# A change to a kernel

A Trainium2 kernel in Tile for eight cores. Each change is traced through the code before it is run; then its result is given, and at the end why.

## The inputs

From the reference program:

~~~python
D_MODEL = 1024
BATCH = 1
SEQ = 512
DEPTH = 1
D_MIX = D_MODEL
D_HGRN = D_MIX // 2
HGRN_HEAD_DIM = 128
HGRN_HEADS = D_HGRN // HGRN_HEAD_DIM
HGRN_CHUNK = 64
D_ATTN = D_MIX - D_HGRN
ATTN_HEAD_DIM = 64
ATTN_HEADS = D_ATTN // ATTN_HEAD_DIM
DILATED_PATTERNS = ((128, 1), (512, 4), (2048, 16))
D_IN_PROJ = 4 * D_HGRN + 3 * D_ATTN
N_EXPERTS = 32
TOP_K = 4
D_EXPERT = D_MODEL
SWIGLU_ALPHA = 1.702
SWIGLU_LIMIT = 7.0
MOE_BLOCK = 128
NORM_EPS = 1e-6
kernel_name = 'hymba_hgrn2_dilated_moe_block'
_drawn_inputs = setup_float32
def setup_float32(seed: int = 0) -> dict:
    key = jax.random.key(0)
    ks = jax.random.split(key, 16)
    f32 = jnp.float32
    nrm = lambda k, shape, scale: jax.random.normal(k, shape, f32) * scale
    return {
        'x': jax.random.normal(ks[0], (BATCH, SEQ, D_MODEL), f32),
        'norm1_g': 1.0 + nrm(ks[1], (DEPTH, D_MODEL), 0.02),
        'w_in': nrm(ks[2], (DEPTH, D_MODEL, D_IN_PROJ), D_MODEL ** -0.5),
        'hgrn_lb_logits': nrm(ks[3], (DEPTH + 1, D_HGRN), 0.5),
        'hgrn_norm_g': 1.0 + nrm(ks[4], (DEPTH, D_HGRN), 0.02),
        'attn_norm_g': 1.0 + nrm(ks[5], (DEPTH, D_ATTN), 0.02),
        'w_out': nrm(ks[6], (DEPTH, D_MIX, D_MODEL), D_MIX ** -0.5),
        'norm2_g': 1.0 + nrm(ks[7], (DEPTH, D_MODEL), 0.02),
        'router_w': nrm(ks[8], (DEPTH, D_MODEL, N_EXPERTS), D_MODEL ** -0.5),
        'router_b': nrm(ks[9], (DEPTH, N_EXPERTS), 0.01),
        'w_up': nrm(ks[10], (DEPTH, N_EXPERTS, D_MODEL, 2 * D_EXPERT), D_MODEL ** -0.5),
        'b_up': nrm(ks[11], (DEPTH, N_EXPERTS, 2 * D_EXPERT), 0.01),
        'w_down': nrm(ks[12], (DEPTH, N_EXPERTS, D_EXPERT, D_MODEL), D_EXPERT ** -0.5),
        'b_down': nrm(ks[13], (DEPTH, N_EXPERTS, D_MODEL), 0.01),
        'final_norm_g': 1.0 + nrm(ks[14], (D_MODEL,), 0.02),
    }
def setup_float32(seed=0):
    import zlib
    import numpy as np
    out = dict(_drawn_inputs(seed))
    spreads = {}
    factors = {'hgrn_norm_g': 3.163, 'b_up': 8.0, 'b_down': 8.0, 'final_norm_g': 2.872}
    for name, (base, spread) in spreads.items():
        noise = np.random.default_rng([zlib.crc32(name.encode()), seed]).standard_normal(out[name].shape)
        drawn = base * np.exp(spread * noise) if base else spread * noise
        out[name] = __import__('jax').numpy.asarray(drawn.astype(out[name].dtype))
    for name, factor in factors.items():
        out[name] = (out[name] * factor).astype(out[name].dtype)
    return out
def setup_inputs():
    return {k: jnp.asarray(v).astype(jnp.bfloat16) for k, v in setup_float32(0).items()}
~~~

## The kernel

This version passes the check below.

~~~python
import numpy as np
import ml_dtypes
import concourse.bass as bass
import concourse.tile as tile
from concourse import mybir
F32 = mybir.dt.float32
BF16 = mybir.dt.bfloat16
F16 = mybir.dt.float16
U8 = mybir.dt.uint8
I32 = mybir.dt.int32
ALU = mybir.AluOpType
ACTF = mybir.ActivationFunctionType
AX = mybir.AxisListType
NP_BF16 = ml_dtypes.bfloat16
EPS = 1e-6
CAP = 64
LOG_FLOOR = float(np.exp(-10.0))
P = 128
GROUPS = [list(range(8))]
def input_shard_spec():
    s8 = ("core_a", "core_b", "hbm")
    return {
        "w_up": (None, s8, None, None),
        "b_up": (None, s8, None),
        "w_down": (None, s8, None, None),
    }
def _consts():
    q = np.arange(P)[:, None]
    k = np.arange(P)[None, :]
    def mult(off):
        d = q - k + off
        c = ((d >= 0) & (d <= 128)).astype(np.uint8)
        c += (d >= 0) & (d % 4 == 0)
        c += (d >= 0) & (d % 16 == 0)
        return c
    codes = np.concatenate([mult(256), mult(128), mult(0)], axis=1)
    ustrict = (q < k).astype(NP_BF16)
    iota1 = np.tile(np.where(np.arange(P) < CAP, np.arange(1, P + 1), -9984)[None, :], (P, 1)).astype(NP_BF16)
    ident = np.eye(P).astype(NP_BF16)
    return np.concatenate([ident, ustrict, iota1], axis=1), codes
def kernel(tc, ins, outs):
    nc = tc.nc
    out = outs[0]
    V, S, G, T, SP = nc.vector, nc.scalar, nc.gpsimd, nc.tensor, nc.sync
    cb_np, cc_np = _consts()
    cb_d = nc.inline_tensor(cb_np, name="cb")
    cc_d = nc.inline_tensor(cc_np, name="cc")
    x_d = ins["x"][0]
    w_in_d = ins["w_in"][0]
    pid = nc.partition_id()
    import contextlib
    with contextlib.ExitStack() as es, nc.allow_non_contiguous_dma("small strided loads"), nc.allow_low_precision("16-bit pipeline"):
        wpool = es.enter_context(tc.sbuf_pool(name="wexp", bufs=2))
        cpool = es.enter_context(tc.sbuf_pool(name="const", bufs=1))
        ppool = es.enter_context(tc.psum_pool(name="psum", bufs=1))
        wox = contextlib.ExitStack()
        wopool = wox.enter_context(tc.sbuf_pool(name="wo", bufs=1, side="right"))
        mix = contextlib.ExitStack()
        def ps(tag, shape, dt=F32, bufs=2):
            return ppool.tile(shape, dt, name=tag, tag=tag, bufs=bufs)
        S.preload_act_table_set("natural_log_exp_and_others")
        zw = cpool.tile([P, 128], BF16, name="zw")
        V.memset(zw[:], 0.0)
        cb = cpool.tile([P, 384], BF16, name="cbt")
        ident = cb[:, 0:128]
        ustrict = cb[:, 128:256]
        iota1 = cb[:, 256:384]
        onesb = cpool.tile([P, P], BF16, name="onesb")
        ones = onesb[:]
        V.memset(ones, 1.0)
        sel = cpool.tile([P, 4, 64], BF16, name="sel")
        identf = cpool.tile([P, P], F32, name="identf")
        identh = cpool.tile([P, P], F16, name="identh")
        xrT = cpool.tile([P, 8, 64], BF16, name="xrT")
        grow = cpool.tile([16, P], BF16, name="grow")
        gcol = cpool.tile([P, 16], F32, name="gcol")
        gcatf = gcol[:, 0:8]
        g2f = gcol[:, 8:16]
        rw = cpool.tile([P, 8, 32], BF16, name="rw")
        rwf = cpool.tile([P, 8, 32], F32, name="rwf")
        rbb = cpool.tile([64, 32], BF16, name="rbb")
        bdn = cpool.tile([32, 1024], BF16, name="bdn")
        bur = cpool.tile([32, 256], BF16, name="bur")
        bu = cpool.tile([P, 2, 32], F32, name="bu")
        x1 = cpool.tile([64, 1024], F32, name="x1")
        eps = cpool.tile([P, 1], F32, name="eps")
        mhalf = cpool.tile([P, 1], F32, name="mhalf")
        V.memset(eps[:], EPS)
        G.memset(mhalf[:], -0.5)
        def rsqrt_act(o, i, tmp):
            S.activation(tmp, i, ACTF.Ln, bias=eps[0 : i.shape[0], :])
            return S.activation(o, tmp, ACTF.Exp, scale=-0.5)
        def rsqrt(o, i):
            G.tensor_scalar(o, i, EPS, None, ALU.add)
            G.tensor_tensor(o, o, mhalf[0 : o.shape[0], :], ALU.pow)
        mpool = mix.enter_context(tc.sbuf_pool(name="mix", bufs=1))
        xt = mpool.tile([P, 4, 1024], BF16, name="xt")
        w_in = mpool.tile([P, 8, 576], BF16, name="w_in")
        w_inh = w_in[:].bitcast(F16)
        cf = mpool.tile([P, 512], F32, name="cft")
        cu = mpool.tile([P, 512], U8, name="cut")
        codes = mpool.tile([P, 384], U8, name="codes")
        g1 = mpool.tile([8, P], BF16, name="g1")
        lbl = mpool.tile([P, 2], BF16, name="lbl")
        w_out = wopool.tile([P, 8, 1024], BF16, name="w_out")
        S.dma_start(out=cb[:, 0:128], in_=cb_d[:, 0:128])
        S.dma_start(out=g1[:], in_=ins["norm1_g"][0].rearrange("(k p) -> k p", p=P))
        for c in range(4):
            SP.dma_start(out=xt[:, c, :], in_=x_d[c * 128 : (c + 1) * 128, :])
        head = pid // 2
        offs = [(512 + head * 128, 0, 128), (head * 128, 128, 128), (2048 + pid * 64, 256, 64), (2560 + pid * 64, 320, 64),
                (1024 + pid * 64, 384, 64), (3072 + pid * 64, 448, 64), (1536 + pid * 64, 512, 64)]
        w_in_v = w_in_d.rearrange("(k p) c -> p k c", p=P)
        for off, o, n in offs:
            SP.dma_start(out=w_in[:, :, o : o + n], in_=w_in_v[:, :, bass.ds(off, n)])
        G.dma_start(out=lbl[:], in_=ins["hgrn_lb_logits"][:, :].rearrange("l c -> c l")[bass.ds(head * 128, 128), :])
        G.dma_start(out=codes[:], in_=cc_d[:, :])
        G.dma_start(out=grow[0:4, :], in_=ins["hgrn_norm_g"][0].rearrange("(k p) -> k p", p=P))
        G.dma_start(out=grow[4:8, :], in_=ins["attn_norm_g"][0].rearrange("(k p) -> k p", p=P))
        G.dma_start(out=grow[8:16, :], in_=ins["norm2_g"][0].rearrange("(k p) -> k p", p=P))
        G.dma_start(out=cb[:, 128:384], in_=cb_d[:, 128:384])
        wov = ins["w_out"][0].rearrange("(k p) c -> p k c", p=P)
        for k in range(0, 8, 4):
            SP.dma_start(out=w_out[:, k : k + 4, :], in_=wov[:, k : k + 4, :])
        SP.dma_start(out=rw[:], in_=ins["router_w"][0].rearrange("(k p) c -> p k c", p=P))
        SP.dma_start(out=rbb[:], in_=ins["router_b"][:, :].broadcast_to([64, 32]))
        SP.dma_start(out=bdn[:], in_=ins["b_down"][0])
        SP.dma_start(out=bur[:], in_=ins["b_up"][0].rearrange("e (m c) -> (e m) c", m=8))
        wu, wd, wq, gates = [], [], [], []
        def alloc_expert(pu, pd_):
            wu.append(pu.tile([P, 8, 8, 256], BF16, name="wu", tag="wu"))
            wd.append(pd_.tile([P, 8, 1024], BF16, name="wd", tag="wd"))
        alloc_expert(wpool, wpool)
        alloc_expert(wpool, wpool)
        order_dep = mybir.DependencyInfo(mybir.DependencyClass.NoSync, mybir.DependencyReason.DATA)
        sync_dep = mybir.DependencyInfo(mybir.DependencyClass.Sync, mybir.DependencyReason.DATA)
        def wdma(o, i):
            one = SP.dma_start(out=o, in_=i)
            if len(wq) >= 3:
                tc.add_manual_dep(one.ins, wq[-3].ins.name, sync_dep, reason="weight stream depth")
            if wq:
                tc.add_manual_dep(one.ins, wq[-1].ins.name, order_dep, reason="weight stream order")
            for n, after in gates:
                if len(wq) == n:
                    tc.add_manual_dep(one.ins, after.ins.name, sync_dep, reason="exchange first")
            wq.append(one)
        def load_up(e):
            uv = ins["w_up"][0, e].rearrange("(k p) c -> p k c", p=P)
            for j in range(8):
                for k in (0, 4) if (e, j) == (1, 3) else (0,):
                    n = 4 if (e, j) == (1, 3) else 8
                    wdma(wu[e][:, j, k : k + n, :], uv[:, k : k + n, j * 256 : (j + 1) * 256])
        def load_down(e):
            dv = ins["w_down"][0, e].rearrange("(k p) c -> p k c", p=P)
            for k, n in ((0, 2), (2, 1), (3, 1), (4, 2), (6, 2)) if e == 0 else ((0, 2), (2, 2), (4, 2), (6, 2)):
                wdma(wd[e][:, k : k + n, :], dv[:, k : k + n, :])
        def load_expert(e):
            load_up(e)
            load_down(e)
        def warm(n, after=None):
            pw = ps("mm", [P, 512], bufs=4)
            with contextlib.ExitStack() as st:
                if after is not None:
                    st.enter_context(tc.issue_after(after.ins))
                for _ in range(n):
                    one = T.matmul(pw[:], zw[:], zw[:].unsqueeze(1).broadcast_to([P, 4, 128]), start=True, stop=True)
            return one
        ssq = mpool.tile([P, 4], F32, name="ssq")
        r1 = mpool.tile([P, 4], F32, name="r1")
        lnt = mpool.tile([P, 4], F32, name="lnt")
        junk = mpool.tile([P, 1024], BF16, name="junk")
        g1f = mpool.tile([P, 8], F32, name="g1f")
        onesf = mpool.tile([P, P], F32, name="onesf")
        xT = mpool.tile([P, 8, 512], BF16, name="xT")
        V.memset(onesf[:], 1.0)
        V.tensor_copy(identf[:], ident)
        V.tensor_copy(identh[:], ident)
        pt = ps("tp", [P, 1024], BF16)
        T.transpose(pt[:, 0:8], g1[:], ident[0:8, 0:8])
        V.tensor_copy(g1f[:], pt[:, 0:8])
        warm(7)
        for c in range(4):
            S.activation(junk[:], xt[:, c, :], ACTF.Square, scale=1.0 / 32, accum_out=ssq[:, c : c + 1])
            pt = ps("tp", [P, 1024], BF16)
            for k in range(8):
                last_t = T.transpose(pt[:, k * 128 : (k + 1) * 128], xt[:, c, k * 128 : (k + 1) * 128], ident)
            warm(2 if c < 3 else 3, last_t)
            (S.copy if c == 3 else V.tensor_copy)(xT[:, :, c * 128 : (c + 1) * 128], pt[:].rearrange("p (k t) -> p k t", k=8))
        rsqrt_act(r1[:], ssq[:], lnt[:])
        def scale_w(eng, o, n):
            eng.tensor_tensor(w_inh[:, :, o : o + n], w_in[:, :, o : o + n], g1f[:].unsqueeze(2).broadcast_to([P, 8, n]), ALU.mult)
        G.tensor_tensor(w_inh[:, 0:4, 0:128], w_in[:, 0:4, 0:128], g1f[:, 0:4].unsqueeze(2).broadcast_to([P, 4, 128]), ALU.mult)
        V.tensor_tensor(w_inh[:, 4:8, 0:128], w_in[:, 4:8, 0:128], g1f[:, 4:8].unsqueeze(2).broadcast_to([P, 4, 128]), ALU.mult)
        scale_w(G, 128, 128)
        scale_w(G, 256, 128)
        scale_w(G, 384, 192)
        def proj(o):
            p_ = ps("mm", [P, 512], bufs=4)
            for k in range(8):
                T.matmul(p_[:], w_inh[:, k, o : o + 128], xT[:, k, :], start=k == 0, stop=k == 7)
            return p_
        lb = mpool.tile([P, 4], F32, name="lb")
        G.tensor_tensor(lb[:, 3:4], lbl[:, 1:2], lbl[:, 0:1], ALU.subtract)
        S.activation(lb[:, 3:4], lb[:, 3:4], ACTF.Exp)
        V.tensor_scalar(lb[:, 3:4], lb[:, 3:4], 1.0, None, ALU.add)
        V.reciprocal(lb[:, 0:1], lb[:, 3:4])
        V.tensor_scalar(lb[:, 1:2], lb[:, 0:1], -1.0, 1.0, ALU.mult, ALU.add)
        V.tensor_scalar(lb[:, 2:3], lb[:, 0:1], -1.0, None, ALU.add)
        lbf = mpool.tile([P, 1], F32, name="lbf")
        V.tensor_scalar(lbf[:], lb[:, 0:1], LOG_FLOOR, None, ALU.max)
        pf = proj(0)
        prb = ps("y", [P, 512])
        for c in range(4):
            dg = mpool.tile([P, P], F32, name="dg", tag="dg", bufs=2)
            V.tensor_scalar(dg[:], identf[:], r1[:, c : c + 1], None, ALU.mult)
            T.matmul(prb[:, c * 128 : (c + 1) * 128], onesf[:], dg[:], start=True, stop=True)
        rB = mpool.tile([P, 512], F32, name="rB")
        S.copy(rB[:], prb[:])
        sig = mpool.tile([P, 512], F32, name="sig")
        lf = mpool.tile([P, 512], F32, name="lf")
        bb = mpool.tile([P, 512], F32, name="bb")
        sig0 = V.tensor_tensor(sig[:], pf[:], rB[:], ALU.mult)
        S.activation(sig[:], sig[:], ACTF.Exp, scale=-1.0)
        S.activation(sig[:], sig[:], ACTF.Ln, bias=onesf[:, 0:1])
        S.activation(sig[:], sig[:], ACTF.Exp, scale=-1.0)
        lf0 = S.activation(lf[:], sig[:], ACTF.Ln, scale=lb[:, 1:2], bias=lbf[:])
        scan = V.tensor_tensor_scan(bb[:], onesf[:, 0:1].broadcast_to([P, 512]), lf[:], 0.0, ALU.mult, ALU.add)
        ksb = mpool.tile([P, 512], F16, name="ksb")
        G.tensor_scalar(ksb[:], sig[:], lb[:, 2:3], lb[:, 1:2], ALU.mult, ALU.add)
        pq = proj(128)
        qsb = mpool.tile([P, 512], F16, name="qsb")
        with tc.issue_after(lf0.ins):
            S.copy(qsb[:], pq[:])
        pa = proj(256)
        aq = mpool.tile([64, 512], F16, name="aq")
        ak = mpool.tile([64, 512], F16, name="ak")
        dd = mpool.tile([P, 512], F32, name="dd", tag="dd0")
        bv = bb[:].rearrange("p (n b) -> p n b", n=32)
        dd16 = V.tensor_tensor(dd[:].rearrange("p (n b) -> p n b", n=32), bv, bv[:, :, 7:8].broadcast_to([P, 32, 16]), ALU.subtract)
        with tc.issue_after(dd16.ins):
            V.tensor_tensor(aq[:], pa[0:64, :], rB[0:64, :], ALU.mult)
            V.tensor_tensor(ak[:], pa[64:128, :], rB[64:128, :], ALU.mult)
        vav = mpool.tile([P, 4, 128], F16, name="vav")
        gr = mpool.tile([P, 4, 64], F32, name="gr")
        sg = mpool.tile([P, 4, 64], F32, name="sg")
        for c2 in range(2):
            p_ = ps("mm", [P, 2, 256], bufs=4)
            for c in range(2):
                for k in range(8):
                    t0 = (c2 * 2 + c) * 128
                    T.matmul(p_[:, c, 0:192], xT[:, k, t0 : t0 + 128], w_inh[:, k, 384:576], start=k == 0, stop=k == 7)
            rb2 = r1[:, c2 * 2 : c2 * 2 + 2].unsqueeze(2)
            for c in range(2):
                with tc.issue_after(lf0.ins):
                    S.activation(vav[:, c2 * 2 + c, :], p_[:, c, 0:128], ACTF.Copy, scale=r1[:, c2 * 2 + c : c2 * 2 + c + 1])
            with tc.issue_after(dd16.ins):
                V.tensor_tensor(gr[:, c2 * 2 : c2 * 2 + 2, :], p_[:, :, 128:192], rb2.broadcast_to([P, 2, 64]), ALU.mult)
        S.activation(sg[:], gr[:], ACTF.Exp, scale=-1.0)
        S.activation(sg[:], sg[:], ACTF.Ln, bias=onesf[:, 0:1])
        S.activation(sg[:], sg[:], ACTF.Exp, scale=-1.0)
        G.tensor_tensor(sg[:], sg[:], gr[:], ALU.mult)
        G.tensor_tensor(sg[:], sg[:], r1[:].unsqueeze(2).broadcast_to([P, 4, 64]), ALU.mult)
        rq = mpool.tile([P, 4], F32, name="rq")
        G.tensor_scalar(rq[:], r1[:], 128.0**-0.5, None, ALU.mult)
        lnm = mpool.tile([P, 512], F32, name="lnm")
        with tc.issue_after(sig0.ins):
            V.tensor_scalar(cf[:, 128:512], codes[:], 0.0, -1e9, ALU.is_equal, ALU.mult)
            V.tensor_scalar(lnm[:, 0:384], codes[:], 1.0, None, ALU.max)
        with tc.issue_after(lf0.ins):
            S.activation(lnm[:, 0:384], lnm[:, 0:384], ACTF.Ln)
        with tc.issue_after(scan.ins):
            V.scalar_tensor_tensor(cf[:, 128:512], lnm[:, 0:384], 8.0, cf[:, 128:512], ALU.mult, ALU.add)
            V.tensor_copy(cf[:, 0:128], cf[:, 128:256])
        G.tensor_tensor(cu[:, 0:128], ustrict, ident, ALU.add)
        G.tensor_copy(cu[:, 128:512].rearrange("p (n k) -> p n k", n=3), cu[:, 0:128].unsqueeze(1).broadcast_to([P, 3, 128]))
        mx = mpool.tile([P, 4], F32, name="mx")
        rs = mpool.tile([P, 4], F32, name="rs")
        pao = ps("y", [P, 512])
        def attend(i):
            n = (i + 1) * 128
            pS = ps("mm", [P, 512], bufs=4)
            T.matmul(pS[:, 0:n], aq[:, i * 128 : (i + 1) * 128], ak[:, 0:n], start=True, stop=True)
            sb_ = mpool.tile([P, 512], F32, name="sS", tag="sS", bufs=2)
            V.tensor_tensor_reduce(sb_[:, 0:n], pS[:, 0:n], cf[:, 512 - n : 512], -0.125, 1e30, ALU.add, ALU.min, mx[:, i : i + 1])
            pb = mpool.tile([P, 512], F16, name="pb", tag="pb", bufs=2)
            S.activation(pb[:, 0:n], sb_[:, 0:n], ACTF.Exp, scale=-1.0, bias=mx[:, i : i + 1], accum_out=rs[:, i : i + 1])
            pt = ps("tp", [P, 512], F16)
            for j in range(i + 1):
                T.transpose(pt[:, j * 128 : (j + 1) * 128], pb[:, j * 128 : (j + 1) * 128], identh[:])
            pbT = mpool.tile([P, 512], F16, name="pbT", tag="pbT", bufs=2)
            V.tensor_copy(pbT[:, 0:n], pt[:, 0:n])
            for j in range(i + 1):
                T.matmul(pao[:, i * 64 : (i + 1) * 64], pbT[:, j * 128 : (j + 1) * 128], vav[:, j, 64:128], start=j == 0, stop=j == i)
        eq = mpool.tile([P, 512], F32, name="eq")
        ek = mpool.tile([P, 512], F32, name="ek")
        S.activation(eq[:], dd[:], ACTF.Exp)
        S.activation(ek[:], dd[:], ACTF.Exp, scale=-1.0)
        G.tensor_tensor(eq[:], eq[:], qsb[:], ALU.mult)
        V.tensor_tensor(ek[:], ek[:], ksb[:], ALU.mult)
        lv = {}
        nb = mpool.tile([P, 1], F32, name="nb")
        for B in (256, 128, 64, 32, 16):
            n = 512 // (2 * B)
            dd = mpool.tile([P, 512], F32, name="dd", tag="dd", bufs=2)
            pp = mpool.tile([P, 512], F16, name=f"pp{B}")
            v4 = lambda t: t[:].rearrange("p (n h b) -> p n h b", n=n, h=2)
            bv, dv, pv_, qv, kv = v4(bb), v4(dd), v4(pp), v4(qsb), v4(ksb)
            cc = bv[:, :, 0, B - 1 : B].broadcast_to([P, n, B])
            if B == 256:
                V.tensor_scalar(nb[:], bb[:, 255:256], -1.0, None, ALU.mult)
                S.activation(pp[:, 0:256], bb[:, 0:256], ACTF.Exp, scale=-1.0, bias=bb[:, 255:256])
                S.activation(pp[:, 256:512], bb[:, 256:512], ACTF.Exp, bias=nb[:])
            else:
                E = G if B in (32, 16) else V
                E.tensor_tensor(dv[:, :, 0, :], cc, bv[:, :, 0, :], ALU.subtract)
                E.tensor_tensor(dv[:, :, 1, :], bv[:, :, 1, :], cc, ALU.subtract)
                S.activation(pp[:], dd[:], ACTF.Exp)
            V.tensor_tensor(pv_[:, :, 0, :], kv[:, :, 0, :], pv_[:, :, 0, :], ALU.mult)
            V.tensor_tensor(pv_[:, :, 1, :], qv[:, :, 1, :], pv_[:, :, 1, :], ALU.mult)
            lv[B] = pp
            if B in (128, 64, 32, 16):
                attend({128: 0, 64: 1, 32: 2, 16: 3}[B])
        pay = mpool.tile([P, 4, 132], F16, name="pay")
        V.reciprocal(rs[:], rs[:])
        rs8 = mpool.tile([P, 4], F32, name="rs8")
        V.tensor_scalar(rs8[:], rs[:], 0.125, None, ALU.mult)
        sa = mpool.tile([P, 4], F32, name="sa")
        for i in range(4):
            S.activation(junk[:, 0:64], pao[:, i * 64 : (i + 1) * 64], ACTF.Square, scale=rs8[:, i : i + 1], accum_out=sa[:, i : i + 1])
        rsqrt_act(sa[:], sa[:], lnt[:])
        V.tensor_tensor(sa[:], sa[:], rs[:], ALU.mult)
        V.tensor_tensor(pay[:, :, 64:128], pao[:, 0:256].rearrange("p (c v) -> p c v", c=4), sa[:].unsqueeze(2).broadcast_to([P, 4, 64]), ALU.mult)
        xT_own = xT[:].rearrange("p k (t s j) -> p k t s j", t=4, s=8)[:, :, :, bass.ds(pid, 1), :].rearrange("p k t s j -> p k t (s j)")
        G.tensor_copy(xrT[:].rearrange("p k (t j) -> p k t j", t=4), xT_own)
        pd = ps("mm", [P, 512], bufs=4)
        po1 = ps("mm", [P, 512], bufs=4)
        po2 = ps("mm", [P, 512], bufs=4)
        for c in range(2):
            T.matmul(po1[:, c * 256 : (c + 1) * 256], lv[256][:, c * 128 : (c + 1) * 128], lv[256][:, 256:512], start=True, stop=True)
        T.matmul(po2[:, 0:128], lv[128][:, 0:128], lv[128][:, 128:256], start=True, stop=True)
        T.matmul(po2[:, 128:256], lv[128][:, 256:384], lv[128][:, 384:512], start=True, stop=True)
        for c in range(4):
            T.matmul(pd[:, c * 128 : (c + 1) * 128], ek[:, c * 128 : (c + 1) * 128], eq[:, c * 128 : (c + 1) * 128], start=True, stop=True)
        for B in (64, 32, 16):
            for g in range(512 // (2 * B)):
                s0 = g * 2 * B
                c, r = s0 // 128, s0 % 128
                T.matmul(pd[r : r + B, s0 + B : s0 + 2 * B], lv[B][:, s0 : s0 + B], lv[B][:, s0 + B : s0 + 2 * B], start=True, stop=True)
        Ad = mpool.tile([P, 512], F16, name="Ad")
        A1 = mpool.tile([P, 512], F16, name="A1")
        A2 = mpool.tile([P, 256], F16, name="A2")
        G.memset(Ad[:], 0.0)
        V.copy_predicated(Ad[:], cu[:], pd[:])
        S.copy(A1[:], po1[:])
        S.copy(A2[:], po2[:, 0:256])
        payb = pay[:, :, 128:132].bitcast(BF16)
        rss = mpool.tile([P, 4], F32, name="rss")
        G.memset(pay[:, :, 130:132], 0.0)
        pho = ps("y", [P, 512])
        blk = {
            (0, 0): Ad[:, 0:128], (1, 1): Ad[:, 128:256], (2, 2): Ad[:, 256:384], (3, 3): Ad[:, 384:512],
            (0, 1): A2[:, 0:128], (2, 3): A2[:, 128:256],
            (0, 2): A1[:, 0:128], (0, 3): A1[:, 128:256], (1, 2): A1[:, 256:384], (1, 3): A1[:, 384:512],
        }
        for i in range(4):
            for s in range(i + 1):
                last_t = T.matmul(pho[:, i * 64 : (i + 1) * 64], blk[(s, i)], vav[:, s, 0:64], start=s == 0, stop=s == i)
        for i in range(4):
            S.activation(junk[:, 0:64], pho[:, i * 64 : (i + 1) * 64], ACTF.Square, scale=rq[:, i : i + 1], accum_out=rss[:, i : i + 1])
        V.tensor_tensor(pay[:, :, 0:64], pho[:, 0:256].rearrange("p (c v) -> p c v", c=4), sg[:], ALU.mult)
        V.tensor_copy(payb[:, :, 0], rss[:])
        pay_done = V.tensor_tensor(payb[:, :, 1], rss[:], payb[:, :, 0], ALU.subtract)
        pt = ps("tp", [P, 1024], BF16)
        with tc.issue_after(last_t.ins):
            T.transpose(pt[:, 0:16], grow[:], ident[0:16, 0:16])
        V.tensor_copy(gcol[:], pt[:, 0:16])
        warm(9, last_t)
        orx = cpool.tile([64, 8, 132], F16, name="orx")
        with tc.collective(replica_groups=GROUPS, shared_outs=[orx[:]], sems=1) as cc_:
            (rv,) = cc_.sems
            inc = cc_.remote_dma_broadcast_einops(orx[:], pay[:], remote_sem=rv, rearrange="R (S j) t c -> S (t j) R c")
            cc_.wait_inc(rv, inc, acquire=[orx[:]])
        mix.close()
        epool = es.enter_context(tc.sbuf_pool(name="moe", bufs=1, reuse_waits="tile"))
        wu.append(epool.tile([P, 8, 8, 256], BF16, name="wu2"))
        mpool = epool
        G.tensor_tensor(rwf[:], rw[:], g2f.unsqueeze(2).broadcast_to([P, 8, 32]), ALU.mult)
        rh = cpool.tile([64, 4], F32, name="rh")
        rl = cpool.tile([64, 4], F32, name="rl")
        orb = orx[:, :, 128:132].bitcast(BF16)
        V.tensor_reduce(rh[:], orb[:, :, 0:2].rearrange("p (h t) o -> p h t o", t=2), AX.XY, ALU.add)
        rsqrt_act(rh[:], rh[:], rl[:])
        on = epool.tile([64, 512], F16, name="on", tag="tt")
        for h in range(4):
            V.tensor_scalar(on[:, h * 128 : (h + 1) * 128].rearrange("p (t v) -> p t v", t=2), orx[:, 2 * h : 2 * h + 2, 0:64], rh[:, h : h + 1], None, ALU.mult)
        onT = epool.tile([P, 8, 64], F16, name="onT")
        oa = epool.tile([64, 512], F16, name="oa", tag="sgm")
        V.tensor_copy(oa[:].rearrange("p (r v) -> p r v", r=8), orx[:, :, 64:128])
        for hf, src in ((1, oa), (0, on)):
            pt = ps("tp", [P, 512], F16)
            for k in range(4):
                T.transpose(pt[:, k * 64 : (k + 1) * 64], src[:, k * 128 : (k + 1) * 128], identh[0:64, 0:64])
            V.tensor_tensor(onT[:, hf * 4 : hf * 4 + 4, :], pt[:, 0:256].rearrange("p (k t) -> p k t", k=4), gcatf[:, hf * 4 : hf * 4 + 4].unsqueeze(2).broadcast_to([P, 4, 64]), ALU.mult)
        s2 = cpool.tile([64, 4], F32, name="s2")
        x1T = epool.tile([P, 8, 64], F32, name="x1T", tag="x1T")
        x1h = epool.tile([P, 8, 64], F16, name="x1h")
        x1q = epool.tile([P, 8, 64], BF16, name="x1q", tag="x1q")
        pl = ps("y", [P, 512])
        pss = ps("y", [P, 512])
        pt = ps("tp", [64, 1024], F16)
        for g in range(2):
            py = ps("mm", [P, 512], bufs=4)
            for m in range(4):
                for i, k in enumerate((4, 5, 6, 7, 0, 1, 2, 3)):
                    T.matmul(py[:, m * 64 : (m + 1) * 64], w_out[:, k, (g * 4 + m) * 128 : (g * 4 + m + 1) * 128], onT[:, k, :], start=i == 0, stop=i == 7)
            ks = slice(g * 4, g * 4 + 4)
            V.tensor_tensor(x1T[:, ks, :], py[:, 0:256].rearrange("p (k t) -> p k t", k=4), xrT[:, ks, :], ALU.add)
            S.activation(x1q[:, ks, :], x1T[:, ks, :], ACTF.Square)
            V.tensor_tensor(x1h[:, ks, :], x1T[:, ks, :], g2f[:, ks].unsqueeze(2).broadcast_to([P, 4, 64]), ALU.mult)
        for g in range(2):
            for k in range(g * 4, g * 4 + 4):
                last_r = T.matmul(pl[0:64, 0:32], x1T[:, k, :], rwf[:, k, :], start=k == 0, stop=k == 7)
            for k in range(g * 4, g * 4 + 4):
                T.matmul(pss[0:64, 0:1], x1q[:, k, :], ones[:, 0:1], start=k == 0, stop=k == 7)
            for k in range(g * 4, g * 4 + 4):
                T.transpose(pt[:, k * 128 : (k + 1) * 128], x1h[:, k, :], identh[:])
        S.activation(s2[:, 3:4], pss[0:64, 0:1], ACTF.Ln, scale=1.0 / 1024, bias=eps[0:64, :])
        S.activation(s2[:, 2:3], s2[:, 3:4], ACTF.Exp, scale=-0.5)
        hall = [epool.tile([P, 4, 512], F16, name=f"hall{i}") for i in range(2)]
        h2p = [epool.tile([64, 512], F16, name=f"h2p{i}") for i in range(2)]
        V.tensor_scalar(h2p[0][:], pt[:, 0:512], s2[:, 2:3], None, ALU.mult)
        S.activation(h2p[1][:], pt[:, 512:1024], ACTF.Copy, scale=s2[:, 2:3])
        gall = epool.tile([P, 4, 32], F16, name="gall")
        with tc.collective(replica_groups=GROUPS, shared_outs=[hall[0][:], gall[:], hall[1][:]], sems=3) as cc_:
            rv, rg, rw_ = cc_.sems
            spread = "R (t j) d -> S (R j) t d"
            inc = cc_.remote_dma_broadcast_einops(hall[0][:], h2p[0][:], remote_sem=rv, repeat=spread, sizes={"t": 4})
            lg = epool.tile([64, 32], F32, name="lg")
            V.scalar_tensor_tensor(lg[:], pl[0:64, 0:32], s2[:, 2:3], rbb[:], ALU.mult, ALU.add)
            t8 = cpool.tile([64, 8], F32, name="t8")
            V.max(t8[:], lg[:])
            nm = cpool.tile([64, 4], F32, name="nm")
            V.tensor_scalar(nm[:, 0:1], t8[:, 0:1], -1.0, None, ALU.mult)
            ex = epool.tile([64, 32], F32, name="ex")
            ex_done = S.activation(ex[:], lg[:], ACTF.Exp, bias=nm[:, 0:1])
            gt = epool.tile([64, 32], F32, name="gt")
            V.scalar_tensor_tensor(gt[:], lg[:], t8[:, 3:4], ex[:], ALU.is_ge, ALU.mult, accum_out=nm[:, 1:2])
            V.reciprocal(nm[:, 2:3], nm[:, 1:2])
            gth = cpool.tile([64, 32], F16, name="gth")
            gates_done = V.tensor_scalar(gth[:], gt[:], nm[:, 2:3], None, ALU.mult)
            ing = cc_.remote_dma_broadcast_einops(gall[:], gth[:], remote_sem=rg, repeat=spread, sizes={"t": 4})
            inw = cc_.remote_dma_broadcast_einops(hall[1][:], h2p[1][:], remote_sem=rw_, repeat=spread, sizes={"t": 4})
            cc_.wait_inc(rg, ing, acquire=[gall[:]])
            cc_.wait_inc(rv, inc, acquire=[hall[0][:]])
            cc_.wait_inc(rw_, inw, acquire=[hall[1][:]])
        wox.close()
        rpool = es.enter_context(tc.sbuf_pool(name="wd2", bufs=1, side="right", reuse_waits="tile"))
        wd.append(rpool.tile([P, 8, 1024], BF16, name="wd2"))
        gates += [(10, pay_done), (17, gates_done)]
        for e in range(3):
            load_expert(e)
        alloc_expert(wpool, wpool)
        tc.keep_in_program_order(S.preload_act_table_set("sigmoid_and_others"))
        gbT = mpool.tile([32, 64], F16, name="gbT")
        pt = ps("tp", [P, 512], F16)
        T.transpose(pt[0:32, 0:64], gth[:], identh[0:64, 0:64])
        V.tensor_copy(gbT[:], pt[0:32, 0:64])
        for hf in range(2):
            py = ps("mm", [P, 512], bufs=4)
            with tc.issue_after(last_r.ins):
                for k in range(4):
                    T.matmul(py[0:64, k * 128 : (k + 1) * 128], x1T[:, hf * 4 + k, :], identf[:], start=k == 0, stop=False)
            T.matmul(py[0:64, :], gbT[:], bdn[:, hf * 512 : (hf + 1) * 512], start=False, stop=True)
            with tc.issue_after(ex_done.ins):
                S.copy(x1[:, hf * 512 : (hf + 1) * 512], py[0:64, :])
        pt = ps("tp", [P, 512], BF16)
        for pr_ in range(2):
            T.transpose(pt[:, pr_ * 32 : pr_ * 32 + 32], bur[:].rearrange("p (j t) -> p t j", t=2)[:, pr_, :], ident[0:32, 0:32])
        V.tensor_copy(bu[:], pt[:, 0:64].rearrange("p (t m) -> p t m", t=2))
        big = wpool.tile([P, 8, 4, 512], BF16, name="big", tag="wu")
        fgb = epool.tile([P, 256], BF16, name="fgb")
        def load_fgb(hf):
            one = SP.dma_start(out=fgb[hf * 32 : (hf + 1) * 32, :], in_=ins["final_norm_g"][hf * 256 : (hf + 1) * 256].unsqueeze(0).broadcast_to([32, 256]))
            tc.add_manual_dep(one.ins, wq[-1].ins.name, order_dep, reason="after the weight stream")
        x1hl = x1[:].bitcast(BF16).rearrange("p (d i) -> p i d", i=2)
        G.tensor_tensor(x1hl[:, 0, :], x1[:], x1hl[:, 1, :], ALU.subtract)
        s16 = epool.tile([P, 16], BF16, name="s16")
        V.tensor_reduce(s16[:], ident.rearrange("p (b j) -> p j b", j=16), AX.X, ALU.add)
        G.memset(sel[:], 0.0)
        for t in range(4):
            G.tensor_copy(sel[:, t, t * 16 : (t + 1) * 16], s16[:])
        fold = epool.tile([P, P], F32, name="fold")
        G.tensor_tensor(fold[:, 0:64], identf[:, 0:64], identf[:, 64:128], ALU.add)
        G.tensor_tensor(fold[:, 64:96], fold[:, 0:32], fold[:, 32:64], ALU.add)
        for q in (0, 1, 3):
            G.tensor_copy(fold[:, q * 32 : (q + 1) * 32], fold[:, 64:96])
        gsl = gall[:, :, bass.ds(pid * 4, 4)]
        mk = epool.tile([P, 4, 4], BF16, name="mk")
        V.tensor_scalar(mk[:], gsl, 0.0, None, ALU.is_gt)
        pc_ = ps("y", [P, 512])
        pp_ = ps("y", [P, 512])
        for c in range(4):
            T.matmul(pc_[:, 0:4], ones, mk[:, c, :], start=c == 0, stop=c == 3)
        for c in range(4):
            for d in range(c):
                T.matmul(pp_[:, c * 4 : c * 4 + 4], ones, mk[:, d, :], start=d == 0, stop=False)
            T.matmul(pp_[:, c * 4 : c * 4 + 4], ustrict, mk[:, c, :], start=c == 0, stop=True)
        cnt = epool.tile([P, 5], I32, name="cnt")
        V.tensor_scalar(cnt[:, 0:4], pc_[:, 0:4], 1.0, float(CAP), ALU.max, ALU.min)
        pos = epool.tile([P, 4, 4], F32, name="pos")
        V.scalar_tensor_tensor(pos[:].rearrange("p c e -> p (c e)"), pp_[:, 0:16], 1.0, mk[:].rearrange("p c e -> p (c e)"), ALU.add, ALU.mult)
        Ss = epool.tile([P, 4, 4, 128], BF16, name="Ss", tag="Ss")
        def select(e):
            for c in range(4):
                one = V.tensor_scalar(Ss[:, c, e, :], iota1, pos[:, c, e : e + 1], None, ALU.is_equal)
            return one
        placed = select(0)
        gsp = epool.tile([P, 4, 4], F16, name="gsp")
        over = epool.tile([P, 1], F32, name="over")
        with tc.issue_after(placed.ins):
            V.tensor_copy(gsp[:], gsl)
            V.tensor_reduce(over[:], pc_[:, 0:4], AX.X, ALU.max)
            V.tensor_scalar(cnt[:, 4:5], over[:], float(CAP), None, ALU.is_gt)
        why = "clamped to 1..128 on the vector engine"
        ET = mybir.EngineType
        engs = (ET.PE, ET.Activation, ET.DVE)
        _, nv = nc.values_load_multi_w_load_instructions(cnt[0:1, 0:4], engines=engs, min_val=1, max_val=CAP, skip_runtime_bounds_check_because=why)
        _, (over1,) = nc.values_load_multi_w_load_instructions(cnt[0:1, 4:5], engines=engs + (ET.SP,), min_val=0, max_val=1, skip_runtime_bounds_check_because="a comparison's result")
        shp = {}
        for eng in (T, S, V):
            regs = [eng.shape_register(e) for e in range(4)]
            one = eng.move_shape(regs, [[(1, nv[e])] for e in range(4)])
            shp[eng] = (regs, one)
        blocks = [[eng.shape_register(4 + e) for e in range(4)] for eng in (S, V)]
        shp4 = [eng.move_shape(b_, [[(1, nv[e]), (128, 4)] for e in range(4)]) for eng, b_ in zip((S, V), blocks)]
        def dyn(eng, e, ap):
            return ap.shape_from_register(shp[eng][0][e])
        XT = []
        def gather(e):
            XT.append(epool.tile([P, 8, 128], BF16, name="XT", tag="XT", bufs=2))
            for kh in range(2):
                pg = ps("mm", [P, 512], bufs=4)
                for k in range(4):
                    for c in range(4):
                        T.matmul(dyn(T, e, pg[:, k * 128 : (k + 1) * 128]), hall[kh][:, c, k * 128 : (k + 1) * 128], dyn(T, e, Ss[:, c, e, :]), start=c == 0, stop=c == 3)
                src = pg[:].rearrange("p (k s) -> p k s", k=4).shape_from_register(blocks[kh][e])
                dst = XT[e][:, kh * 4 : kh * 4 + 4, :].shape_from_register(blocks[kh][e])
                if kh == 0:
                    S.activation(dst, src, ACTF.Copy)
                else:
                    one = V.tensor_copy(dst, src)
            return one
        hold = [tc.issue_after(one.ins) for _, one in shp.values()] + [tc.issue_after(one.ins) for one in shp4]
        for h_ in hold:
            es.enter_context(h_)
        with tc.issue_after(gather(0).ins):
            for e in range(1, 4):
                select(e)
        pgs = ps("y", [P, 512])
        gs = epool.tile([P, 4], F32, name="gs")
        STt = epool.tile([P, 4, 512], BF16, name="STt")
        for e in range(4):
            for c in range(4):
                T.matmul(pgs[:, e : e + 1], Ss[:, c, e, :], gsp[:, c, e : e + 1], start=c == 0, stop=c == 3)
            pt = ps("tp", [P, 512], BF16)
            for c in range(4):
                T.transpose(pt[:, c * 128 : (c + 1) * 128], Ss[:, c, e, :], ident)
            S.copy(STt[:, e, :], pt[:])
        V.tensor_copy(gs[:], pgs[:, 0:4])
        ggs = [epool.tile([P, 4, 128], BF16, name=f"gg{i}") for i in range(2)]
        lls = [epool.tile([P, 4, 128], BF16, name=f"ll{i}") for i in range(2)]
        for t_ in ggs + lls:
            G.memset(t_[:], 0.0)
        Ysb = epool.tile([P, 4, 1024], BF16, name="Ysb")
        pre = [big[:, 6, :, :], big[:, 7, :, :]]
        def early(i):
            hf, c = divmod(i, 4)
            py = ps("mm", [P, 512], bufs=4)
            for e in range(3):
                T.matmul(py[:], STt[:, e, c * 128 : (c + 1) * 128], Ysb[:, e, hf * 512 : (hf + 1) * 512], start=e == 0, stop=e == 2)
            if i % 2 == 0:
                V.tensor_copy(pre[hf][:, c, :], py[:])
            else:
                S.copy(pre[hf][:, c, :], py[:])
        def spill():
            bu_ = big[:, 2:6, :, :].rearrange("p m b c -> p m (b c)").rearrange("p m (k c) -> p m k c", k=8)
            w_ = bu_.rearrange("p m k (j t) -> p k m t j", t=2)
            wdx = wpool.tile([P, 8, 1024], BF16, name="wd", tag="wd")
            gsx = epool.tile([P, 1], F32, name="gsx")
            xt_ = epool.tile([P, 8, 128], BF16, name="XT", tag="XT", bufs=2)
            stx = epool.tile([P, 512], BF16, name="x1q", tag="x1q")
            hid = epool.tile([P, 8, 128], BF16, name="hid", tag="hid", bufs=2)
            tmp = [epool.tile([P, 4, 128], BF16, name=n_, tag=n_) for n_ in ("sgm", "tt")]
            for _ in range(-(-512 // CAP) - 1):
                V.tensor_scalar(pos[:], pos[:], -float(CAP), None, ALU.add)
                for e in range(4):
                    uv = ins["w_up"][0, e].rearrange("(k p) c -> p k c", p=P)
                    dv = ins["w_down"][0, e].rearrange("(k p) c -> p k c", p=P)
                    S.dma_start(out=wdx[:], in_=dv)
                    for c in range(4):
                        V.tensor_scalar(Ss[:, c, 0, :], iota1, pos[:, c, e : e + 1], None, ALU.is_equal)
                    for kh in range(2):
                        pg = ps("mm", [P, 512], bufs=4)
                        for k in range(4):
                            for c in range(4):
                                T.matmul(pg[:, k * 128 : (k + 1) * 128], hall[kh][:, c, k * 128 : (k + 1) * 128], Ss[:, c, 0, :], start=c == 0, stop=c == 3)
                        V.tensor_copy(xt_[:, kh * 4 : kh * 4 + 4, :], pg[:].rearrange("p (k s) -> p k s", k=4))
                    pgx = ps("y", [P, 512])
                    pt = ps("mm", [P, 512], BF16, bufs=4)
                    for c in range(4):
                        T.matmul(pgx[:, 0:1], Ss[:, c, 0, :], gsp[:, c, e : e + 1], start=c == 0, stop=c == 3)
                        T.transpose(pt[:, c * 128 : (c + 1) * 128], Ss[:, c, 0, :], ident)
                    V.tensor_copy(gsx[:], pgx[:, 0:1])
                    V.tensor_copy(stx[:], pt[:])
                    for mg in range(2):
                        pgl = ps("mm", [P, 512], bufs=4)
                        pli = ps("mm", [P, 512], bufs=4)
                        for m in range(4):
                            j = (mg * 4 + m) * 256
                            S.dma_start(out=bu_[:, m, :, :], in_=uv[:, :, j : j + 256])
                        for m in range(4):
                            col = e * 8 + mg * 4 + m
                            ms = slice(m * 128, (m + 1) * 128)
                            for t_, pt_ in ((0, pgl), (1, pli)):
                                for k in range(8):
                                    T.matmul(pt_[:, ms], w_[:, k, m, t_, :], xt_[:, k, :], start=k == 0, stop=k == 7)
                            V.tensor_scalar(ggs[0][:, m, :], pgl[:, ms], bu[:, 0, col : col + 1], 7.0, ALU.add, ALU.min)
                            V.tensor_scalar(lls[0][:, m, :], pli[:, ms], bu[:, 1, col : col + 1], 7.0, ALU.add, ALU.min)
                        swiglu(ggs[0], lls[0], hid[:, mg * 4 : (mg + 1) * 4, :], tmp)
                    for hf in range(2):
                        py = ps("y", [P, 512])
                        for m in range(8):
                            T.matmul(py[:], hid[:, m, :], wdx[:, m, hf * 512 : (hf + 1) * 512], start=m == 0, stop=m == 7)
                        V.tensor_scalar(Ysb[:, 3, hf * 512 : (hf + 1) * 512], py[:], gsx[:], None, ALU.mult)
                    for hf in range(2):
                        for c in range(4):
                            py = ps("mm", [P, 512], bufs=4)
                            T.matmul(py[:], stx[:, c * 128 : (c + 1) * 128], Ysb[:, 3, hf * 512 : (hf + 1) * 512], start=True, stop=True)
                            V.tensor_tensor(pre[hf][:, c, :], py[:], pre[hf][:, c, :], ALU.add)
        def swiglu(gg, ll, o, tmp=None):
            sgm, tt = tmp or [epool.tile([P, 4, 128], BF16, name=n_, tag=n_) for n_ in ("sgm", "tt")]
            S.activation(sgm[:], gg[:], ACTF.Sigmoid, scale=1.702)
            V.tensor_scalar(tt[:], ll[:], -7.0, 7.0, ALU.max, ALU.min)
            V.scalar_tensor_tensor(tt[:], tt[:], 1.0, gg[:], ALU.add, ALU.mult)
            V.tensor_tensor(o, tt[:], sgm[:], ALU.mult)
        def residual(a):
            for q in range(4):
                for i in range(2):
                    T.matmul(px[a][q * 32 : (q + 1) * 32, 0:256], ident[0:64, a * 32 : (a + 1) * 32], x1hl[:, i, q * 256 : (q + 1) * 256], start=i == 0, stop=False)
        yT = epool.tile([P, 8, 128], BF16, name="yT", tag="x1T")
        G.memset(yT[:], 0.0)
        def down_t(e, hid, pyt, mg):
            for m in range(mg * 4, mg * 4 + 4):
                for d in range(8):
                    T.matmul(dyn(T, e, pyt[d // 4][:, d % 4 * 128 : (d % 4 + 1) * 128]), wd[e][:, m, d * 128 : (d + 1) * 128], dyn(T, e, hid[:, m, :]), start=m == 0 and d % 4 == 0, stop=m == 7 and d % 4 == 3)
            for h in range(2) if mg else ():
                S.activation(yT[:, h * 4 : h * 4 + 4, :].shape_from_register(blocks[0][e]), pyt[h][:].rearrange("p (b s) -> p b s", b=4).shape_from_register(blocks[0][e]), ACTF.Copy)
        def rows(e):
            pt = ps("tp", [P, 1024], BF16)
            for d in range(8):
                T.transpose(pt[:, d * 128 : (d + 1) * 128], yT[:, d, :], ident)
            V.tensor_scalar(Ysb[:, e, 0:512], pt[:, 0:512], gs[:, e : e + 1], None, ALU.mult)
            S.activation(Ysb[:, e, 512:1024], pt[:, 512:1024], ACTF.Copy, scale=gs[:, e : e + 1])
        def down(e, hid, late):
            pys = [ps("y", [P, 512]) for _ in range(2)]
            for m in range(8):
                for hf in range(2):
                    T.matmul(pys[hf][:], hid[:, m, :], wd[e][:, m, hf * 512 : (hf + 1) * 512], start=m == 0, stop=m == 7)
                if m % 2 and m // 2 < len(late):
                    early(late[m // 2])
                if e == 3 and m % 4 == 3:
                    residual(m // 4)
            V.tensor_scalar(Ysb[:, e, 0:512], pys[0][:], gs[:, e : e + 1], None, ALU.mult)
            S.activation(Ysb[:, e, 512:1024], pys[1][:], ACTF.Copy, scale=gs[:, e : e + 1])
        half = lambda i: big[:, i, :, :].rearrange("p (t b) d -> p t (b d)", b=2)
        ysb = [half(4), half(5)]
        yrx = [half(0), half(1)]
        def combine(a):
            for t in range(2):
                c = a * 2 + t
                for hf in range(2):
                    cols = slice(hf * 512, (hf + 1) * 512)
                    py = ps("mm", [P, 512], bufs=4)
                    T.matmul(py[:], STt[:, 3, c * 128 : (c + 1) * 128], Ysb[:, 3, cols], start=True, stop=hf == 0)
                    if hf == 0:
                        V.tensor_tensor(ysb[a][:, t, cols], py[:], pre[hf][:, c, :], ALU.add)
                    else:
                        T.matmul(py[:], identh[:], pre[hf][:, c, :], start=False, stop=True)
                        S.copy(ysb[a][:, t, cols], py[:])
        for e in range(4):
            if e == 1:
                load_expert(3)
                for q in range(4):
                    load_fgb(q)
            uv = wu[e][:].rearrange("p m k (j t) -> p k m t j", t=2)
            hid = epool.tile([P, 8, 128], BF16, name="hid", tag="hid", bufs=2)
            for mg in range(2):
                pgl = ps("mm", [P, 512], bufs=4)
                pli = ps("mm", [P, 512], bufs=4)
                for m in range(4):
                    if e > 0 and mg == 0 and m == 1:
                        rows(e - 1)
                    if e == 3 and mg * 4 + m > 0:
                        early(mg * 4 + m - 1)
                    for t_, pt_ in ((0, pgl), (1, pli)):
                        for k in range(8):
                            T.matmul(dyn(T, e, pt_[:, m * 128 : (m + 1) * 128]), uv[:, k, mg * 4 + m, t_, :], dyn(T, e, XT[e][:, k, :]), start=k == 0, stop=k == 7)
                gg, ll = ggs[mg], lls[mg]
                for m in range(4):
                    col = e * 8 + mg * 4 + m
                    V.tensor_scalar(dyn(V, e, gg[:, m, :]), dyn(V, e, pgl[:, m * 128 : (m + 1) * 128]), bu[:, 0, col : col + 1], 7.0, ALU.add, ALU.min)
                    S.activation(dyn(S, e, ll[:, m, :]), dyn(S, e, pli[:, m * 128 : (m + 1) * 128]), ACTF.Identity, bias=bu[:, 1, col : col + 1])
                swiglu(gg, ll, hid[:, mg * 4 : (mg + 1) * 4, :])
            if e < 3:
                gather(e + 1)
                pyt = [ps("y", [P, 512]) for _ in range(2)]
                down_t(e, hid, pyt, 0)
                down_t(e, hid, pyt, 1)
            else:
                px = [ps("tp", [P, 512]) for _ in range(2)]
                early(7)
                for arm in tc.Switch({en: over1 for en in engs + (ET.SP,)}, 2):
                    if arm == 1:
                        spill()
                    tc.keep_in_program_order(S.preload_act_table_set("natural_log_exp_and_others"))
                    down(e, hid, ())
                    combine(0)
                    combine(1)
        s3 = epool.tile([P, 8], F32, name="s3")
        jk = epool.tile([P, 256], BF16, name="jk", tag="x1q")
        of = [epool.tile([P, 256], BF16, name=f"of{a}", tag=g_) for a, g_ in enumerate(("x1T", "Ss"))]
        fin = [big[:, 2 + a, :, :].rearrange("p u (v d) -> p (u v) d", v=2) for a in range(2)]
        with tc.collective(replica_groups=GROUPS, shared_outs=yrx + fin, sems=4) as cc_:
            incs, sums = [], []
            for a in range(2):
                incs.append(cc_.remote_dma_broadcast_einops(yrx[a], ysb[a], remote_sem=cc_.sems[a], rearrange="R (S j) t d -> S (R j) t d"))
            for a in range(2):
                cc_.wait_inc(cc_.sems[a], incs[a], acquire=[yrx[a]])
                for q in range(4):
                    for t in range(2):
                        last_s = T.matmul(px[a][q * 32 : (q + 1) * 32, 0:256], sel[:, a * 2 + t, a * 32 : (a + 1) * 32], yrx[a][:, t, q * 256 : (q + 1) * 256], start=False, stop=t == 1)
            for a in range(2):
                with tc.issue_after(scaled.ins) if a else contextlib.nullcontext():
                    S.activation(jk[:], px[a][:, 0:256], ACTF.Square, scale=1.0 / 32, accum_out=s3[:, a * 4 : a * 4 + 1])
                pq_ = ps("y", [P, 512])
                with tc.issue_after(last_s.ins):
                    T.matmul(pq_[:, 0:1], fold[:], s3[:, a * 4 : a * 4 + 1], start=True, stop=True)
                scaled = rsqrt_act(s3[:, a * 4 + 1 : a * 4 + 2], pq_[:, 0:1], s3[:, a * 4 + 2 : a * 4 + 3])
                V.scalar_tensor_tensor(of[a][:], px[a][:, 0:256], s3[:, a * 4 + 1 : a * 4 + 2], fgb[:], ALU.mult, ALU.mult)
            for a in range(2):
                incs.append(cc_.remote_dma_broadcast_einops(fin[a], of[a][:], remote_sem=cc_.sems[2 + a], repeat="R (q t j) d -> S (R j) (q t) d", sizes={"q": 4, "t": 2}))
            for a in range(2):
                cc_.wait_inc(cc_.sems[2 + a], incs[2 + a], acquire=[fin[a]])
        for a in range(2):
            SP.dma_start(out=out[0].rearrange("(t p) (q d) -> p q t d", p=P, q=4)[:, :, a * 2 : a * 2 + 2, :], in_=fin[a].rearrange("p (q t) d -> p q t d", q=4))
~~~

## The check

Each version is built for the chip and then run in the instruction-level simulator with its race detector on. The run must end, and the outputs must be finite and agree with the reference within bounds. A version can fail by a data race, a semaphore race, a deadlock, NaN or inf, wrong values, a read of memory that it has not written, or a refusal by the build. The simulator fills memory that was never written with NaN and refuses most reads of bytes that still belong to an earlier tile. Tile gives a tile its slot at its first write; tiles of one tag take their slots in the order in which the code first writes them, while other ready work may be reordered; a deadlock over slots is found when the kernel is built. The race detector takes semaphore waits and drains, with what follows from them, as order. Queue order serves between TensorE's matmuls and transposes, except in the row-tile case below; on another engine it does not order a compute instruction's write after an earlier compute instruction's read, whatever the distance. It also counts as data races, when nothing orders them, two engines on one PSUM bank and 32-partition quadrant, reads included; two matmuls from different row tiles of one tiling mode into one bank and quadrant; and two Pool instructions in which different Q7 cores both read or both write the same 16 partitions, the cores being counted from each operand's start partition. A wait on an engine's compute instruction covers its earlier compute instructions. Most reads of SBUF or PSUM bytes last written under another tensor's name are refused, padding included.

## Change 1, to the kernel above

~~~diff
--- before.py
+++ after.py
@@ -3,6 +3,7 @@
 import concourse.bass as bass
 import concourse.tile as tile
 from concourse import mybir
+from concourse.libnrt import PhysicalAddress, get_dma_mask_from_physical, logical_to_physical_core_id
 F32 = mybir.dt.float32
 BF16 = mybir.dt.bfloat16
 F16 = mybir.dt.float16
@@ -13,10 +14,18 @@
 AX = mybir.AxisListType
 NP_BF16 = ml_dtypes.bfloat16
 EPS = 1e-6
-CAP = 64
+CAP = 128
 LOG_FLOOR = float(np.exp(-10.0))
 P = 128
 GROUPS = [list(range(8))]
+LANES = 8
+def to_rank0(arm):
+    phys = logical_to_physical_core_id(arm.logical - arm.logical % 8, arm.node_id_4)
+    mask = get_dma_mask_from_physical(arm.pa.phys, phys)
+    lanes = [1 << b for b in range(16) if mask >> b & 1][:LANES]
+    assert len(lanes) == LANES
+    pa = PhysicalAddress.from_phys(phys)
+    return {"pid": pa.pnc, "routing_id": pa.rid, "dma_engine_mask": sum(lanes)}
 def input_shard_spec():
     s8 = ("core_a", "core_b", "hbm")
     return {
@@ -456,7 +465,7 @@
         wox.close()
         rpool = es.enter_context(tc.sbuf_pool(name="wd2", bufs=1, side="right", reuse_waits="tile"))
         wd.append(rpool.tile([P, 8, 1024], BF16, name="wd2"))
-        gates += [(10, pay_done), (17, gates_done)]
+        gates += [(11, pay_done), (17, gates_done)]
         for e in range(3):
             load_expert(e)
         alloc_expert(wpool, wpool)
@@ -729,7 +738,8 @@
         s3 = epool.tile([P, 8], F32, name="s3")
         jk = epool.tile([P, 256], BF16, name="jk", tag="x1q")
         of = [epool.tile([P, 256], BF16, name=f"of{a}", tag=g_) for a, g_ in enumerate(("x1T", "Ss"))]
-        fin = [big[:, 2 + a, :, :].rearrange("p u (v d) -> p (u v) d", v=2) for a in range(2)]
+        fin = [nc.dram_tensor(f"fin{a}", (256, 1024), BF16)[:, :] for a in range(2)]
+        fin_by = [f_.rearrange("(t r j) (q d) -> r q t j d", t=2, r=8, q=4) for f_ in fin]
         with tc.collective(replica_groups=GROUPS, shared_outs=yrx + fin, sems=4) as cc_:
             incs, sums = [], []
             for a in range(2):
@@ -747,9 +757,11 @@
                     T.matmul(pq_[:, 0:1], fold[:], s3[:, a * 4 : a * 4 + 1], start=True, stop=True)
                 scaled = rsqrt_act(s3[:, a * 4 + 1 : a * 4 + 2], pq_[:, 0:1], s3[:, a * 4 + 2 : a * 4 + 3])
                 V.scalar_tensor_tensor(of[a][:], px[a][:, 0:256], s3[:, a * 4 + 1 : a * 4 + 2], fgb[:], ALU.mult, ALU.mult)
-            for a in range(2):
-                incs.append(cc_.remote_dma_broadcast_einops(fin[a], of[a][:], remote_sem=cc_.sems[2 + a], repeat="R (q t j) d -> S (R j) (q t) d", sizes={"q": 4, "t": 2}))
-            for a in range(2):
-                cc_.wait_inc(cc_.sems[2 + a], incs[2 + a], acquire=[fin[a]])
-        for a in range(2):
-            SP.dma_start(out=out[0].rearrange("(t p) (q d) -> p q t d", p=P, q=4)[:, :, a * 2 : a * 2 + 2, :], in_=fin[a].rearrange("p (q t) d -> p q t d", q=4))
+            for arm in tc.SwitchCoreId([ET.Pool, ET.SP], n=256):
+                rank = arm.logical % 8
+                for a in range(2):
+                    cc_.remote_dma(fin_by[a][rank], of[a][:], remote_sem=cc_.sems[2 + a], **to_rank0(arm))
+                if rank == 0:
+                    for a in range(2):
+                        cc_.wait_inc(cc_.sems[2 + a], 8 * LANES, acquire=[fin[a]])
+                        SP.dma_start(out=out[0, a * 256 : (a + 1) * 256, :], in_=fin[a])
~~~

### Trace

1. Hunks in order.
 - An import of three names from `concourse.libnrt`.
 - `CAP` 64 → 128. It reaches `iota1`, the clamp of `cnt`, `max_val`, the `over` comparison and the trip count of `spill`.
 - `LANES = 8` and `to_rank0`, which returns `pid`, `routing_id` and `dma_engine_mask`.
 - `gates`: index 10 → 11 for `pay_done`.
 - `fin` moves from `big[:, 2 + a]` in SBUF to two DRAM tensors of (256, 1024) BF16, with a view `fin_by`.
 - The final broadcast, its waits on all cores and the eight-way stores give way to `SwitchCoreId` with one `remote_dma` per `a`. Waits and stores remain only where `rank == 0`. Semaphores `cc_.sems[2]` and `cc_.sems[3]`.

2. CAP in the constants. `np.where(np.arange(P) < CAP, np.arange(1, P + 1), -9984)` now takes the first branch for all 128 columns, giving 1..128. Are these exact in BF16? Integers up to 256 are, so `is_equal` against the F32 `pos` matches each rank exactly. A token that is not chosen has `pos` 0 through the product with `mk`, and no column holds 0. Ranks above 128 match nothing, as ranks above 64 did before.

3. Counts. `cnt[:, 0:4]` is clamped to 1..128, and `max_val=CAP` agrees. Shape registers get `(1, n)` with n ≤ 128, and `blocks` get `(1, n), (128, 4)`. The last element for n = 128 is 3·128 + 127 = 511, inside `pg` viewed as 4 × 128. For `dyn(T, e, pg[:, k * 128 : (k + 1) * 128])` the slice is 128 wide, so n = 128 fills it and does not reach the next slice. One bank is 512 F32, so the limit holds.

4. Do slots 64..127 reach bytes never written? For e = 0 and, say, n = 70: `gather` writes 70 columns of each slice of `pg`, the copies move 70 columns to `XT`, and the up matmuls read `dyn(T, e, XT[e][:, k, :])`, again 70. `gg` and `ll` are cleared whole by `G.memset(t_[:], 0.0)` and then get 70 columns, so `swiglu` reads defined values in all 128. `down_t` reads 70 columns of `hid` and writes 70 columns per d.

 Its first matmul in each bank has `start` true at m = 0, d % 4 = 0. That clears the bits of the bank, and d = 1, 2, 3 overwrite by the rule of PSUM that the Trainium skill gives under the has_written bits. `yT` is cleared once, and later experts may leave old finite columns there.

 Does a stale column add something wrong? `rows` multiplies by `gs`, the sum of `Ss` columns times gates. An empty column of `Ss` is all zero, so `gs` and the row of `STt` are zero for it. For e = 3, `down` reads all of `hid`; columns past n are finite leftovers and meet the same zeros.

5. The spill arm. With CAP 128 an average of 512·4/32 = 64 tokens per expert leaves a wide margin, so `over1` should be 0. If it were taken, the loop makes 4 − 1 = 3 trips, subtracting 128 each, covering ranks 129..512. Arithmetic holds either way.

6. The gate. `load_up(0)` issues indices 0..7. `load_down(0)` issues 8 (0,2), 9 (2,1), 10 (3,1), 11 (4,2), 12 (6,2). The sync edge on `pay_done` now sits on 11. Index 10 writes `wd[0][:, 3:4]`, in a `wd` slot whose first user is expert 0, so no release has to come first. Could index 11 hold SP for ever? `pay_done` needs only loads issued from SP, Activation and Pool ahead of the stream in program order and none of the weights. No cycle appears; the move is one of timing.

7. Index map of the new exchange. Partition p of `of[a]` comes from `px[a][q * 32 : (q + 1) * 32]`. `sel[:, t, t * 16 : (t + 1) * 16]` places token j of tile t at 16t + j, and the slice `a * 32` keeps t = 2a, 2a + 1. So p = 32q + 16t + j, with 256 columns for d.

 `fin_by[a][rank]` is [4, 2, 16, 256] in order q t j d, the same element order: 32768 elements on each side. The address is row 128t + 16r + j, column 256q + d. First case, rank 0, p = 0: row 0, column 0. Middle, rank 3, p = 53 (q 1, t 1, j 5): row 128 + 48 + 5 = 181, column 256. Last, rank 7, p = 127: row 255, column 768.

 Is this the token order? `xT_own` splits tokens as `(t s j)` with t = 4, s = 8, j = 16, so token = 128(2a + t) + 16r + j. The store to `out[0, a * 256 : (a + 1) * 256, :]` agrees. Eight ranks × 128 pieces of 256 fill 256 × 1024 exactly, so the store reads nothing unwritten.

8. Operand legality. The source is SBUF with partitions on dim 0, a plain BF16 to BF16 copy; the destination is DRAM, where stepped dims are free. Pieces are 512 bytes. The destination lists four dims against two in the source. Whether `remote_dma` asks for equal shapes is not in the printed lines.

9. Semaphore counts. The mask has 8 bits, asserted. Each sender's copy on 8 engines gives 8 increments if each engine posts one, and 8 senders give 64, equal to `8 * LANES`. The Trainium skill's account of DMA semaphores says only the full count means that data landed, and partial counts mix engines; here the wait asks for the full sum over all senders. A separate semaphore for each `a` keeps the two streams from filling each other's count. The outer dims 4 and 128 could confine a copy to fewer engines; the page says SWDGE still posts from all engines, and how a mask alters that is unseen.

10. Order on `of` and `fin`. `of[a]` is written on the Vector engine before the switch, and its send depends on that. `of[0]` is in tag `x1T` and `of[1]` in `Ss`; nothing later takes these slots. `fin` has no earlier writer and is in `shared_outs`, so the collective's readiness covers rank 0's buffer. The SP store follows `wait_inc` with `acquire=[fin[a]]`, in the same arm, and SP is among the switch's engines. Rows from different senders are disjoint.

11. Removed waits. Cores 1..7 no longer wait on `sems[2 + a]`; nobody sends to them there, and they read no `fin`. No wait without an increment remains. Rank 0's own arm sends both copies to itself before waiting, so it cannot starve its own count.

12. Output. Only rank 0 writes `out`. Whether the other seven copies are compared is not shown. Deliberate gathering at rank 0 suggests one is read, though no printed line settles it.

13. Weighing. CAP, gate, layout and counts close. What stays open is builder acceptance of the 4-D destination, of conditional `wait_inc`, and which cores' outputs count. The riskiest new access is SP's read of `fin[a]`, closed by `cc_.wait_inc(cc_.sems[2 + a], 8 * LANES, acquire=[fin[a]])`. The forecast is a pass, with a build refusal or unwritten outputs on other cores as the next candidates.

Verdict before the run: it passes the check (chance of passing: 69 in 100).

### Result

The version passed the check.

## Why change 1 passed

A near version read memory that it had not written, or went out of bounds:

~~~text
concourse.bass_interp.WorkerFailure: Worker process crashed during simulation: 2 (exit code 1), 3 (exit code 1), 4 (exit code 1), 5 (exit code 1), 6 (exit code 1), 7 (exit code 1), 8 (exit code 1)
Worker 2 raised RuntimeError: Attempt to read data for sbuf tensor big_821 (id: 122) accessed memory that's potentially conflicting with
- wu_174 (line 140, id: 34)
(The other workers' errors are in this exception's `raised`, and on stderr.)
~~~

From that version to this one:

~~~diff
--- before.py
+++ after.py
@@ -19,5 +19,5 @@
 P = 128
 GROUPS = [list(range(8))]
-LANES = 4
+LANES = 8
 def to_rank0(arm):
     phys = logical_to_physical_core_id(arm.logical - arm.logical % 8, arm.node_id_4)
@@ -466,5 +466,5 @@
         rpool = es.enter_context(tc.sbuf_pool(name="wd2", bufs=1, side="right", reuse_waits="tile"))
         wd.append(rpool.tile([P, 8, 1024], BF16, name="wd2"))
-        gates += [(10, pay_done), (17, gates_done)]
+        gates += [(11, pay_done), (17, gates_done)]
         for e in range(3):
             load_expert(e)
@@ -739,5 +739,6 @@
         jk = epool.tile([P, 256], BF16, name="jk", tag="x1q")
         of = [epool.tile([P, 256], BF16, name=f"of{a}", tag=g_) for a, g_ in enumerate(("x1T", "Ss"))]
-        fin = [big[:, 2 + a, :, :].rearrange("p u (v d) -> p (u v) d", v=2) for a in range(2)]
+        fin = [nc.dram_tensor(f"fin{a}", (256, 1024), BF16)[:, :] for a in range(2)]
+        fin_by = [f_.rearrange("(t r j) (q d) -> r q t j d", t=2, r=8, q=4) for f_ in fin]
         with tc.collective(replica_groups=GROUPS, shared_outs=yrx + fin, sems=4) as cc_:
             incs, sums = [], []
@@ -757,15 +758,10 @@
                 scaled = rsqrt_act(s3[:, a * 4 + 1 : a * 4 + 2], pq_[:, 0:1], s3[:, a * 4 + 2 : a * 4 + 3])
                 V.scalar_tensor_tensor(of[a][:], px[a][:, 0:256], s3[:, a * 4 + 1 : a * 4 + 2], fgb[:], ALU.mult, ALU.mult)
-            for arm in tc.SwitchCoreId([ET.Pool], n=256):
+            for arm in tc.SwitchCoreId([ET.Pool, ET.SP], n=256):
                 rank = arm.logical % 8
                 for a in range(2):
-                    cc_.remote_dma(fin[a][:, rank, :], of[a][:], remote_sem=cc_.sems[2 + a], **to_rank0(arm))
+                    cc_.remote_dma(fin_by[a][rank], of[a][:], remote_sem=cc_.sems[2 + a], **to_rank0(arm))
                 if rank == 0:
                     for a in range(2):
                         cc_.wait_inc(cc_.sems[2 + a], 8 * LANES, acquire=[fin[a]])
-        for a in range(2):
-            for q in range(4):
-                dst = out[0, a * 256 : (a + 1) * 256, q * 256 : (q + 1) * 256].rearrange("(t s j) d -> t j s d", t=2, s=8)
-                for t in range(2):
-                    p0 = q * 32 + t * 16
-                    (SP if t == 0 else S).dma_start(out=dst[t], in_=fin[a][p0 : p0 + 16, :, :])
+                        SP.dma_start(out=out[0, a * 256 : (a + 1) * 256, :], in_=fin[a])
~~~

The riskiest place is the read of `fin[a]` for the final store. Only rank 0 receives it: `to_rank0` aims every `cc_.remote_dma(fin_by[a][rank], ...)` at one core. A store run on any other core would read bytes that no one filled there. The store `SP.dma_start(out=out[0, a * 256 : (a + 1) * 256, :], in_=fin[a])` stands under `if rank == 0:`, so cores 1 to 7 never read it.

The near version also sent only to rank 0, on 4 lanes and into `fin[a][:, rank, :]`, but its stores stood after the switch, on all cores, with `fin` cut from `big`. `big` takes a slot of tag `wu`. On seven cores nothing had written those parts under that name, so the read was refused as conflicting with `wu_174`. Workers 2 to 8 failed and worker 1 is not listed. Seven failures of eight fit the seven cores that receive nothing; the message does not print ranks. The rule is the check's own: most reads of SBUF or PSUM bytes last written under another tensor's name are refused.

On rank 0 the read is ordered by `cc_.wait_inc(cc_.sems[2 + a], 8 * LANES, acquire=[fin[a]])`. It only declares the count, and a reader inside that arm waits for that arm's count: 8 senders × 8 lanes = 64. The piece map fills 256 × 1024 exactly, so the store reads only written bytes.

On a chip. No chip run of this version is shown, and a pass in the simulator leaves that open.

The trace in hindsight. The forecast was right. Step 11 decided it: cores 1..7 "read no `fin`", with step 10 tying the store to the wait "in the same arm" and step 7 showing full coverage.

No step breaks the forecast. Step 11 is too strong where it says that cores 1..7 no longer wait on `sems[2 + a]`: the join pads the other arms' totals and the kernel's end waits for announced counts, so cores 1 to 7 still meet that wait and depend on the padding. `wait_inc`, as it is called here, also holds no engine by itself.

The recounted numbers stand: 64 increments, row 181 for p = 53, index 10 as `(3,1)`, and 3 spill trips.

Guesses in steps 8, 9 and 12: the four-dim destination, one increment per masked engine, and the other cores' outputs. The pass settles the first two for the simulator, and shows that unwritten outputs on seven cores are accepted.

To carry over. When an exchange that used to reach all cores is narrowed to one receiver, check that every read of the received buffer, the final store included, runs only on that core, where the others have not written the buffer, and behind the `wait_inc` that declares the count.
